# A change to a kernel

A Trainium2 kernel in Tile. Each change is traced through the code before it is run; then its result is given, and at the end why.

## The inputs

From the reference program:

~~~python
D_MODEL = 1024
BATCH = 1
SEQ = 1024
DEPTH = 1
DEC_BATCH = 1
DEC_SEQ = 32
PAST_LEN = 512
CHUNK = 64
D_MIX = D_MODEL
D_CONV = D_MIX // 2
D_RET = D_MIX - D_CONV
N_RET_HEADS = 4
HEAD_DIM = D_RET // N_RET_HEADS
CONV_WIDTH = 31
D_FF = 2816
ROPE_THETA = 10000.0
EPS = 1e-6
D_IN = 2 * D_CONV + 4 * D_RET
kernel_name = "hybrid_conformer_retention_stream_step"
_first_inputs = setup_inputs
_narrow_inputs = setup_inputs
~~~

The reference program's inputs, by name, type and shape:

~~~text
x_prompt: float32 [1, 1024, 1024]
x_sample: float32 [1, 32, 1024]
state_conv: float32 [1, 1, 30, 512]
state_ret: float32 [1, 1, 4, 128, 128]
ffn1_norm_pre: float32 [1, 1024]
ffn1_w_gate: float32 [1, 1024, 2816]
ffn1_w_up: float32 [1, 1024, 2816]
ffn1_w_down: float32 [1, 2816, 1024]
ffn1_norm_post: float32 [1, 1024]
mix_norm_pre: float32 [1, 1024]
w_in: float32 [1, 1024, 3072]
conv_w: float32 [1, 31, 512]
conv_b: float32 [1, 512]
conv_ln_g: float32 [1, 512]
conv_ln_b: float32 [1, 512]
ret_gn_g: float32 [1, 512]
w_out: float32 [1, 1024, 1024]
mix_norm_post: float32 [1, 1024]
ffn2_norm_pre: float32 [1, 1024]
ffn2_w_gate: float32 [1, 1024, 2816]
ffn2_w_up: float32 [1, 1024, 2816]
ffn2_w_down: float32 [1, 2816, 1024]
ffn2_norm_post: float32 [1, 1024]
~~~

## The kernel

This version passes the check below.

~~~python
import heapq
from contextlib import ExitStack
import numpy as np
import concourse.bass as bass
import concourse.tile as tile
from concourse import mybir
from concourse._compat import with_exitstack
F32 = mybir.dt.float32
F32R = mybir.dt.float32r
AF = mybir.ActivationFunctionType
ALU = mybir.AluOpType
P = 128
D = 1024
KD = D // P
FF = 2816
NF = FF // P
TS = 32
TP = 1024
T = TS + TP
PAST = 512
CH = [(0, 416), (416, 384), (800, 256)]
RCH = [[(0, TS), (32, P), (160, P), (288, P)], [(0, P), (128, P), (256, P)], [(0, P), (128, P)]]
GAP = 30
LCH = [(0, 446), (446, 384), (830, 256)]
LGR = [[(0, P), (128, P), (256, P), (384, 62)], RCH[1], RCH[2]]
NCV = 4
CW = 31
H = 4
EPS = 1e-6
GROUPS = [[0, 1, 2], [3, 4, 5], [6, 7, 8], [9, 10, 11], [12, 13, 14], [15, 16, 17], [18, 19], [20, 21]]
GAMMA = [1.0 - 2.0 ** (-5 - h) for h in range(H)]
VEC = {}
_o = 0
for _n, _w in (("f1pre", 8), ("f1post", 8), ("mpre", 8), ("mpost", 8), ("f2pre", 8), ("f2post", 8),
               ("cw", NCV * CW), ("cb", NCV), ("lg", NCV), ("lb", NCV), ("gn", H), ("zc", H), ("ex", H)):
    VEC[_n] = _o
    _o += _w
NVEC = _o
TB = 4
NWL = 7
TAP = 1.5
RT = (2.5, 6.0, 1.0, 4.0)
@with_exitstack
def layer_kernel(ctx: ExitStack, tc: tile.TileContext, a: dict, o: dict):
    nc = tc.nc
    PS = bass.MemoryType.PSUM
    cst = ctx.enter_context(tc.tile_pool(name="cst", bufs=1))
    wsp = ctx.enter_context(tc.tile_pool(name="wsp", bufs=6))
    raw = ctx.enter_context(tc.tile_pool(name="raw", bufs=2))
    yp = ctx.enter_context(tc.tile_pool(name="yp", bufs=1))
    act = ctx.enter_context(tc.tile_pool(name="act", bufs=17))
    tmp = ctx.enter_context(tc.tile_pool(name="tmp", bufs=2))
    sml = ctx.enter_context(tc.tile_pool(name="sml", bufs=2))
    psm = ctx.enter_context(tc.tile_pool(name="psm", bufs=4, space=PS))
    pss = ctx.enter_context(tc.tile_pool(name="pss", bufs=2, space=PS))
    drm = ctx.enter_context(tc.tile_pool(name="drm", bufs=1, space=bass.MemoryType.DRAM))
    vec = cst.tile([P, NVEC], F32, name="vec")
    idn = cst.tile([P, P], F32, name="idn")
    idh = cst.tile([P, P], F32, name="idh")
    one = cst.tile([P, P], F32, name="one")
    mhalf = cst.tile([P, 4], F32, name="mhalf")
    on512 = cst.tile([P, P], F32, name="on512")
    rcol = [cst.tile([P, 4], F32, name=f"rcol{c}") for c in range(len(CH))]
    rbc = [cst.tile([P, n], F32, name=f"rbc{c}") for c, (_, n) in enumerate(CH)]
    uid = [0]
    def nm(s):
        uid[0] += 1
        return f"{s}_{uid[0]}"
    now = [0.0]
    pend = []
    def later(dt, fn):
        uid[0] += 1
        heapq.heappush(pend, (now[0] + dt, uid[0], fn))
    def advance(dt):
        now[0] += dt
        while pend and pend[0][0] <= now[0]:
            heapq.heappop(pend)[2]()
    def step():
        t, _, fn = heapq.heappop(pend)
        now[0] = max(now[0], t)
        fn()
    def flush():
        while pend:
            step()
    def col(name, i):
        return vec[:, VEC[name] + i:VEC[name] + i + 1]
    def weight(src, eng=None):
        r = raw.tile([P, KD, P], F32, name=nm("raw"), tag="raw")
        nc.sync.dma_start(out=r, in_=src.rearrange("p (k c) -> p k c", k=KD))
        hi = wsp.tile([P, KD, P], F32R, name=nm("whi"), tag="wh")
        lo = wsp.tile([P, KD, P], F32R, name=nm("wlo"), tag="wl")
        nc.scalar.activation(hi, r, AF.Copy)
        (eng or nc.gpsimd).tensor_tensor(lo, r, hi, ALU.subtract)
        return hi, lo
    def xtile(c, dt, s):
        return act.tile([P, CH[c][1]], dt, name=nm(s), tag=f"x{c}")
    def ttile(n, s, tag="t"):
        return tmp.tile([P, LCH[0][1]], F32, name=nm(s), tag=tag, bufs=TB if tag == "t" else 1 if tag == "dg" else 2)[:, :n]
    def gemm(ps, wx):
        last = len(wx) - 1
        n = ps.shape[1]
        for i, ((wh, wl), (xh, xl)) in enumerate(wx):
            nc.tensor.matmul(ps, wh, xh, start=i == 0, stop=False)
            nc.tensor.matmul(ps, wh, xl, start=False, stop=False)
            nc.tensor.matmul(ps, wl, xh, start=False, stop=i == last)
            advance(3 * (n / 2400 + 0.0025))
    def ytile(c, k, s):
        return yp.tile([P, CH[c][1]], F32, name=nm(s), tag=f"y{c}_{k}")
    def proj(c, w, xn, s):
        while len(xn[c]) < KD or None in xn[c]:
            step()
        p = mmt(CH[c][1], s)
        gemm(p, [((w[0][:, k], w[1][:, k]), xn[c][k]) for k in range(KD)])
        return p
    def mmt(n, s):
        return psm.tile([P, 512], F32, name=nm(s), tag="mm")[:, :n]
    def stt(n, s, tag="st"):
        return pss.tile([P, 512], F32, name=nm(s), tag=tag)[:, :n]
    def norm(ss, n, groups, inv, ident, done, rpre=None, rout=None, dt=(1.0, 2.5)):
        def first():
            m = len(groups)
            sp = stt(4, "sp")
            for j, (r0, w) in enumerate(groups):
                e = min(r0 + P, n)
                nc.tensor.matmul(sp[:e - r0, j:j + 1], ss[:, r0:e], one[:, 0:1], start=True, stop=True)
            full = [(P, 0, m)] if min(w for _, w in groups[-1:]) == P else [(P, 0, m - 1), (groups[-1][1], m - 1, m)]
            v = sml.tile([P, 4], F32, name=nm("v"), tag="v")
            r = rout if rout is not None else sml.tile([P, 4], F32, name=nm("r"), tag="r")
            for w, j0, j1 in full:
                vv, ss_, rr = v[:w, j0:j1], sp[:w, j0:j1], r[:w, j0:j1]
                if rpre is not None:
                    rp = rpre[:w, j0:j1]
                    t = sml.tile([P, 4], F32, name=nm("v2"), tag="v2")[:w, j0:j1]
                    nc.vector.tensor_tensor(t, ss_, rp, ALU.mult)
                    nc.vector.tensor_tensor(t, t, rp, ALU.mult)
                    ss_ = t
                nc.vector.tensor_scalar(vv, ss_, inv, EPS, ALU.mult, ALU.add)
                nc.gpsimd.tensor_tensor(rr, vv, mhalf[:w, j0:j1], ALU.pow)
                if rpre is not None:
                    nc.vector.tensor_tensor(rr, rr, rp, ALU.mult)
            dg = ttile(n, "dg", "dg")
            runs = []
            for j, (r0, w) in enumerate(groups):
                if runs and runs[-1][2] == w:
                    runs[-1][3] += 1
                else:
                    runs.append([j, r0, w, 1])
            for j, r0, w, k in runs:
                nc.vector.tensor_tensor(
                    dg[:w, r0:r0 + k * w].rearrange("p (j i) -> p j i", j=k),
                    ident[:w, None, :w].to_broadcast([w, k, w]),
                    r[:w, j:j + k, None].to_broadcast([w, k, w]),
                    ALU.mult,
                )
            def second():
                bc = stt(n, "bc", "op")
                for _, r0, w, k in runs:
                    nc.tensor.matmul(bc[:, r0:r0 + k * w], one[:w, :], dg[:w, r0:r0 + k * w], start=True, stop=True)
                done(bc)
            later(dt[1], second)
        later(dt[0], first)
    def square(s, t, n):
        if s is None:
            s = ttile(n, "ss", "ss")
            nc.scalar.activation(s, t, AF.Square)
        else:
            q = ttile(n, "sq")
            nc.scalar.activation(q, t, AF.Square)
            nc.vector.tensor_tensor(s, s, q, ALU.add)
        return s
    def split_x(c, xs, g, k):
        hi = xtile(c, F32R, "xh")
        lo = xtile(c, F32R, "xl")
        nc.scalar.activation(hi, xs, AF.Copy, scale=col(g, k))
        nc.vector.scalar_tensor_tensor(lo, xs, col(g, k), hi, ALU.mult, ALU.subtract)
        return hi, lo
    def pre_norm(c, ss):
        n = CH[c][1]
        norm(ss, n, RCH[c], 1.0 / D, idn, lambda bc: nc.scalar.activation(rbc[c], bc, AF.Copy), rout=rcol[c])
    def load_x(c, src):
        o0, n = CH[c]
        xs = []
        for k in range(KD):
            t = xtile(c, F32, "x")
            nc.sync.dma_start(out=t, in_=src[k, :, o0:o0 + n])
            xs.append(t)
        return xs
    def post_norm(c, ss, ys, xs, g, half, dst, gpre, rpre, nxt):
        o0, n = CH[c]
        def done(bc):
            s2 = None
            for k in range(KD):
                nc.vector.scalar_tensor_tensor(ys[k], ys[k], col(g, k), bc, ALU.mult, ALU.mult)
                (nc.vector if gpre is None and k % 2 else nc.gpsimd).tensor_tensor(xs[k], xs[k], ys[k], ALU.add)
                nc.sync.dma_start(out=dst[k, :, o0:o0 + n], in_=xs[k])
                if gpre:
                    nxt[c].append(split_x(c, xs[k], gpre, k))
                    s2 = square(s2, xs[k], n)
            if gpre:
                pre_norm(c, s2)
        norm(ss, n, RCH[c], 1.0 / D, idh if half else idn, done, rpre=rpre)
    def glu_unit(c, wg, wu, xn, ffp):
        n = CH[c][1]
        pg = proj(c, wg, xn, "pg")
        tg = ttile(n, "tg", "sg")
        nc.vector.tensor_tensor(tg, pg, rbc[c], ALU.mult)
        pu = proj(c, wu, xn, "pu")
        sg = ttile(n, "sg")
        nc.scalar.activation(sg, tg, AF.Silu)
        h32 = ttile(n, "h32")
        nc.vector.tensor_tensor(h32, sg, pu, ALU.mult)
        hi = ffp.tile([P, n], F32R, name=nm("hh"), tag=f"hh{c}")
        lo = ffp.tile([P, n], F32R, name=nm("hl"), tag=f"hl{c}")
        nc.scalar.activation(hi, h32, AF.Copy)
        nc.vector.tensor_tensor(lo, h32, hi, ALU.subtract)
        return hi, lo
    def ffn(xn, wgu, wdn, res, gpost, dst, gpre, ffp):
        ys = [[None] * KD for _ in CH]
        nxt = [[] for _ in CH]
        for gi, grp in enumerate(GROUPS):
            hs = {}
            runs = [grp[:2]] + [[f] for f in grp[2:]] if gi == 0 else [[f] for f in grp]
            for run in runs:
                ws = [(weight(wgu[f, 0]), weight(wgu[f, 1])) for f in run]
                for c in range(len(CH)):
                    for f, (wg, wu) in zip(run, ws):
                        hs[f, c] = glu_unit(c, wg, wu, xn, ffp)
            wd = [weight(wdn[f]) for f in grp]
            last = gi == len(GROUPS) - 1
            if last:
                xs = [load_x(c, res) for c in range(len(CH))]
            for c, (o0, n) in enumerate(CH):
                ss = None
                for k in range(KD):
                    pd = mmt(n, "pd")
                    gemm(pd, [((w[0][:, k], w[1][:, k]), hs[f, c]) for f, w in zip(grp, wd)])
                    if gi == 0:
                        ys[c][k] = ytile(c, k, "y")
                        nc.scalar.activation(ys[c][k], pd, AF.Copy)
                    else:
                        nc.vector.tensor_tensor(ys[c][k], ys[c][k], pd, ALU.add)
                    if last:
                        ss = square(ss, ys[c][k], n)
                if last:
                    post_norm(c, ss, ys[c], xs[c], gpost, True, dst, gpre, rcol[c], nxt)
        return nxt
    def mixer(xn, mx):
        W = CW - 1 + TS + CW - 1 + TP
        msk = mx.tile([P, P], F32, name="msk")
        nc.sync.dma_start(out=msk, in_=a["msk"])
        cos, sin = [], []
        for c, (o0, n) in enumerate(CH):
            for lst, k, x in ((cos, 4, "cos"), (sin, 5, "sin")):
                t = ytile(c, k, x)
                nc.sync.dma_start(out=t, in_=a[x][:, o0:o0 + n])
                lst.append(t)
        rv = mx.tile([P, len(CH), 4, H], F32, name="rv")
        ut = []
        for i in range(NCV):
            u = mx.tile([P, W], F32, name=nm("u"), tag="uc", bufs=5)
            nc.sync.dma_start(out=u[:, 0:CW - 1], in_=a["sconv"][:, i, :])
            nc.gpsimd.memset(u[:, CW - 1 + TS:2 * (CW - 1) + TS], 0.0)
            ut.append(u)
        for i0 in (0, 2):
            pair = [(i, weight(a["wb"][i]), weight(a["wa"][i])) for i in (i0, i0 + 1)]
            for c, (o0, n) in enumerate(CH):
                for i, wb, wa in pair:
                    pb = proj(c, wb, xn, "pb")
                    tb = ttile(n, "tb", "sg")
                    nc.vector.tensor_tensor(tb, pb, rbc[c], ALU.mult)
                    pa = proj(c, wa, xn, "pa")
                    sg = ttile(n, "sgm")
                    nc.scalar.activation(sg, tb, AF.Sigmoid)
                    ta = ttile(n, "ta")
                    nc.vector.tensor_tensor(ta, pa, rbc[c], ALU.mult)
                    u = ut[i]
                    if c == 0:
                        nc.gpsimd.tensor_tensor(u[:, CW - 1:CW - 1 + TS], sg[:, :TS], ta[:, :TS], ALU.mult)
                        nc.gpsimd.tensor_tensor(u[:, 2 * (CW - 1) + TS:2 * (CW - 1) + n], sg[:, TS:], ta[:, TS:], ALU.mult)
                    else:
                        nc.gpsimd.tensor_tensor(u[:, 2 * (CW - 1) + o0:2 * (CW - 1) + o0 + n], sg, ta, ALU.mult)
            if i0 == 0:
                for c, (o0, n) in enumerate(CH):
                    nc.gpsimd.tensor_tensor(cos[c], cos[c], rbc[c], ALU.mult)
                    nc.gpsimd.tensor_tensor(sin[c], sin[c], rbc[c], ALU.mult)
                    for j, (_, L) in enumerate(RCH[c]):
                        nc.vector.tensor_scalar(rv[:L, c, j], vec[:L, VEC["zc"]:VEC["zc"] + H], rcol[c][:L, j:j + 1], None, ALU.mult)
        cv = []
        def conv():
            for i in range(NCV):
                u = ut[i]
                nc.sync.dma_start(out=o["convs"][:, i, :], in_=u[:, TS:TS + CW - 1])
                nc.sync.dma_start(out=o["convp"][:, i, :], in_=u[:, W - (CW - 1):])
                cc = mx.tile([P, W], F32, name=nm("cv"), tag="uc", bufs=5)[:, :W - (CW - 1)]
                w = VEC["cw"] + i * CW
                m = W - (CW - 1)
                nc.vector.tensor_scalar(cc, u[:, 0:m], vec[:, w:w + 1], col("cb", i), ALU.mult, ALU.add)
                yield
                for j in range(1, CW):
                    nc.vector.scalar_tensor_tensor(cc, u[:, j:j + m], vec[:, w + j:w + j + 1], cc, ALU.mult, ALU.add)
                    yield
                cv.append(cc)
        taps = conv()
        def tap():
            if next(taps, 0) is None:
                later(TAP, tap)
        tap()
        r32 = [[None] * len(CH) for _ in range(H)]
        S = {}
        cr = [[None] * KD for _ in CH]
        def retain(h, c, j, r0, L, t):
            smp = L == TS
            o0 = CH[c][0]
            q, k, v = (t[x][:, r0:r0 + L] for x in "qkv")
            def first():
                kp = stt(P, "kp")
                nc.tensor.transpose(kp[:L], k, idn)
                sp = stt(L, "spp")
                nc.tensor.matmul(sp[:L], k, q, start=True, stop=True)
                kt = sml.tile([P, P], F32, name=nm("kt"), tag="kt")
                nc.scalar.activation(kt[:L], kp[:L], AF.Copy, scale=float(GAMMA[h] ** L))
                vp = stt(P, "vp")
                nc.tensor.transpose(vp[:L], v, idn)
                vt = sml.tile([P, P], F32, name=nm("vt"), tag="vt")
                nc.scalar.activation(vt[:L], vp[:L], AF.Copy, scale=rv[:L, c, j, h:h + 1])
                sm = sml.tile([P, P], F32, name=nm("sm"), tag="sm")
                nc.vector.tensor_tensor(sm[:L, :L], sp[:L], msk[:L, :L], ALU.mult)
                later(RT[0], lambda: second(kt, vt, sm))
            def second(kt, vt, sm):
                if smp:
                    R = sml.tile([P, P], F32, name=nm("st0"), tag="st0", bufs=1)
                    nc.sync.dma_start(out=R, in_=a["sret"][:, h, :])
                else:
                    R = S.get(h)
                up = stt(P, "up")
                nc.tensor.matmul(up, kt[:L], vt[:L], start=True, stop=True)
                op = stt(P, "op", "op")
                nc.tensor.matmul(op[:L], sm[:L, :L], vt[:L], start=True, stop=R is None)
                if R is not None:
                    nc.tensor.matmul(op[:L], q, R, start=False, stop=True)
                Sn = sml.tile([P, P], F32, name=nm("S"), tag="S", bufs=3)
                if R is None:
                    nc.scalar.activation(Sn, up, AF.Copy)
                else:
                    nc.vector.scalar_tensor_tensor(Sn, R, float(GAMMA[h] ** L), up, ALU.mult, ALU.add)
                if smp:
                    nc.sync.dma_start(out=o["rets"][:, h, :], in_=Sn)
                else:
                    S[h] = Sn
                    if o0 + r0 + L == T:
                        nc.sync.dma_start(out=o["retp"][:, h, :], in_=Sn)
                bs = sml.tile([P, 6], F32, name=nm("bs"), tag="bs")
                mv = sml.tile([P, 2], F32, name=nm("mv"), tag="mv")
                nc.vector.bn_stats(bs[:L], op[:L])
                nc.vector.bn_aggr(mv[:L], bs[:L])
                rs = sml.tile([P, 2], F32, name=nm("rs"), tag="rs")
                nc.vector.tensor_scalar(rs[:L, 0:1], mv[:L, 1:2], vec[:L, VEC["ex"] + h:VEC["ex"] + h + 1], None, ALU.add)
                nc.gpsimd.tensor_tensor(rs[:L, 1:2], rs[:L, 0:1], mhalf[:L, 0:1], ALU.pow)
                on = sml.tile([P, P], F32, name=nm("on"), tag="on")
                nc.vector.tensor_scalar(on[:L], op[:L], mv[:L, 0:1], rs[:L, 1:2], ALU.subtract, ALU.mult)
                later(RT[1], lambda: third(on))
            def third(on):
                rp = stt(L, "rp")
                nc.tensor.transpose(rp, on[:L], idn[:L, :L])
                if r32[h][c] is None:
                    r32[h][c] = ytile(c, h, "r32")
                r = r32[h][c][:, r0:r0 + L]
                nc.vector.scalar_tensor_tensor(r, rp, col("gn", h), t["g"][:, r0:r0 + L], ALU.mult, ALU.mult)
                if j == len(RCH[c]) - 1 and h == H - 1:
                    for hh in range(H):
                        n = CH[c][1]
                        hi = xtile(c, F32R, "rh")
                        lo = xtile(c, F32R, "rl")
                        nc.scalar.activation(hi, r32[hh][c], AF.Copy)
                        nc.vector.tensor_tensor(lo, r32[hh][c], hi, ALU.subtract)
                        cr[c][NCV + hh] = (hi, lo)
            later(RT[2] + RT[3] * j, first)
        def conv_norm(c):
            l0, n = LCH[c]
            cs = [cv[i][:, l0:l0 + n] for i in range(NCV)]
            s = ttile(n, "cs", "ss")
            nc.gpsimd.tensor_tensor(s, cs[0], cs[1], ALU.add)
            nc.gpsimd.tensor_tensor(s, s, cs[2], ALU.add)
            nc.gpsimd.tensor_tensor(s, s, cs[3], ALU.add)
            def mean():
                mb = stt(n, "mb", "op")
                nc.tensor.matmul(mb, on512, s, start=True, stop=True)
                s2 = None
                for i in range(NCV):
                    nc.vector.tensor_tensor(cs[i], cs[i], mb, ALU.subtract)
                    s2 = square(s2, cs[i], n)
                norm(s2, n, LGR[c], 1.0 / (NCV * P), idn, scale)
            def scale(bc):
                for i in range(NCV):
                    cn = ttile(n, "cn")
                    nc.vector.tensor_tensor(cn, cs[i], bc, ALU.mult)
                    nc.scalar.activation(cn, cn, AF.Silu, scale=col("lg", i), bias=col("lb", i))
                    hi = xtile(c, F32R, "ch")
                    lo = xtile(c, F32R, "cl")
                    for d0, s0, m in ([(0, 0, TS), (TS, TS + GAP, n - TS - GAP)] if c == 0 else [(0, 0, n)]):
                        nc.scalar.activation(hi[:, d0:d0 + m], cn[:, s0:s0 + m], AF.Copy)
                        nc.vector.tensor_tensor(lo[:, d0:d0 + m], cn[:, s0:s0 + m], hi[:, d0:d0 + m], ALU.subtract)
                    cr[c][i] = (hi, lo)
            later(2.5, mean)
        for h in range(H):
            w = {x: weight(a["w" + x][h]) for x in "qkvg"}
            for c, (o0, n) in enumerate(CH):
                ts_ = {}
                for x in "qkvg":
                    p = proj(c, w[x], xn, "p" + x)
                    t = mx.tile([P, CH[0][1]], F32, name=nm(x), tag=x, bufs=2)[:, :n] if x in "qk" else ytile(c, 6 if x == "v" else 7, x)
                    if x in "qk":
                        sw = ttile(n, "sw")
                        nc.scalar.activation(sw[0:64], p[64:128], AF.Copy)
                        nc.scalar.activation(sw[64:128], p[0:64], AF.Copy)
                        nc.vector.tensor_tensor(t, p, cos[c], ALU.mult)
                        nc.gpsimd.tensor_tensor(sw, sw, sin[c], ALU.mult)
                        nc.gpsimd.tensor_tensor(t, t, sw, ALU.add)
                    elif x == "v":
                        nc.scalar.activation(t, p, AF.Copy)
                    else:
                        nc.vector.tensor_tensor(t, p, rbc[c], ALU.mult)
                        nc.scalar.activation(t, t, AF.Silu)
                    ts_[x] = t
                for j, (r0, L) in enumerate(RCH[c]):
                    retain(h, c, j, r0, L, ts_)
                if h == H - 1:
                    for _ in taps:
                        pass
                    conv_norm(c)
        return cr
    def out_proj(cr, res, gpost, dst, gpre):
        nxt = [[] for _ in CH]
        xs = {}
        ys = [[] for _ in CH]
        for cs in ((0, 1), (2,)):
            ss = {c: None for c in cs}
            for k0 in range(0, KD, 2):
                ws = [weight(a["wo"][k]) for k in (k0, k0 + 1)]
                for c in cs:
                    n = CH[c][1]
                    for k, w in enumerate(ws, k0):
                        p = proj(c, w, cr, "po")
                        y = ytile(c, k, "y")
                        nc.scalar.activation(y, p, AF.Copy)
                        ys[c].append(y)
                        ss[c] = square(ss[c], y, n)
            for c in cs:
                xs[c] = load_x(c, res)
                post_norm(c, ss[c], ys[c], xs[c], gpost, False, dst, gpre, None, nxt)
        return nxt
    x1 = drm.tile([KD, P, T], F32, name="x1")
    x2 = drm.tile([KD, P, T], F32, name="x2")
    with tc.manual_schedule(engines={mybir.EngineType.PE}):
        nc.sync.dma_start(out=vec, in_=a["vec"])
        xs = [load_x(c, a["x"]) for c in range(len(CH))]
        nc.sync.dma_start(out=idn, in_=a["idn"])
        nc.vector.memset(one, 1.0)
        nc.vector.memset(mhalf, -0.5)
        nc.vector.memset(on512, 1.0 / (NCV * P))
        nc.vector.tensor_scalar(idh, idn, 0.5, None, ALU.mult)
        xn = [[split_x(c, xs[c][k], "f1pre", k) for k in range(KD)] for c in range(len(CH))]
        for c in range(len(CH)):
            ss = None
            for k in range(KD):
                ss = square(ss, xs[c][k], CH[c][1])
            pre_norm(c, ss)
        with tc.tile_pool(name="ff1", bufs=3) as ffp:
            xn = ffn(xn, a["wgu1"], a["wd1"], a["x"], "f1post", x1, "mpre", ffp)
        with tc.tile_pool(name="mx", bufs=1) as mx:
            xn = out_proj(mixer(xn, mx), x1, "mpost", x2, "f2pre")
        with tc.tile_pool(name="ff2", bufs=3) as ffp:
            ffn(xn, a["wgu2"], a["wd2"], x2, "f2post", o["y"], None, ffp)
            flush()
def constants():
    half = P // 2
    pos = np.concatenate([np.arange(PAST, PAST + TS), np.arange(TP)]).astype(np.float32)
    inv = (np.float64(10000.0) ** (-np.arange(half) / half)).astype(np.float32)
    ang = (pos[None, :] * inv[:, None]).astype(np.float32).astype(np.float64)
    cos, sin = np.cos(ang), np.sin(ang)
    s = P ** -0.5
    g = np.array(GAMMA)
    i = np.arange(P)
    msk = i[None, :] >= i[:, None]
    zc = s * g[None, :] ** (-(i[:, None] + 1.0))
    ex = EPS * g[None, :] ** (-2.0 * (i[:, None] + 1.0))
    f = lambda v: np.ascontiguousarray(v, dtype=np.float32)
    return dict(
        cos=f(np.concatenate([cos, cos])), sin=f(np.concatenate([-sin, sin])),
        msk=f(msk), idn=f(np.eye(P)),
    ), f(np.concatenate([zc, ex], axis=1))
def kernel(**inputs):
    import concourse.bacc as bacc
    from concourse.bass_utils import run_bass_kernel_spmd
    w = {k: np.asarray(v) for k, v in inputs.items()}
    def tiles(m):
        kk, nn = m.shape[0] // P, m.shape[1] // P
        return np.ascontiguousarray(m.reshape(kk, P, nn, P).transpose(2, 1, 0, 3)).reshape(nn, P, kk * P)
    def cols(v):
        return v.reshape(-1, P).T
    arrays, tails = constants()
    x = np.concatenate([w["x_sample"][0], w["x_prompt"][0]], axis=0)
    arrays["x"] = np.ascontiguousarray(x.T).reshape(KD, P, T)
    for i in ("1", "2"):
        arrays["wgu" + i] = np.stack([tiles(w[f"ffn{i}_w_gate"][0]), tiles(w[f"ffn{i}_w_up"][0])], axis=1)
        arrays["wd" + i] = np.ascontiguousarray(w[f"ffn{i}_w_down"][0]).reshape(NF, P, D)
    win = tiles(w["w_in"][0])
    for n, j in (("wa", 0), ("wb", 4), ("wq", 8), ("wk", 12), ("wv", 16), ("wg", 20)):
        arrays[n] = np.ascontiguousarray(win[j:j + 4])
    arrays["wo"] = tiles(w["w_out"][0])
    arrays["sconv"] = np.ascontiguousarray(w["state_conv"][0, 0].T.reshape(NCV, P, CW - 1).transpose(1, 0, 2))
    arrays["sret"] = np.ascontiguousarray(w["state_ret"][0, 0].transpose(1, 0, 2))
    arrays["vec"] = np.ascontiguousarray(np.concatenate(
        [cols(w[n][0]) for n in ("ffn1_norm_pre", "ffn1_norm_post", "mix_norm_pre", "mix_norm_post", "ffn2_norm_pre", "ffn2_norm_post")]
        + [w["conv_w"][0].T.reshape(NCV, P, CW).transpose(1, 0, 2).reshape(P, NCV * CW)]
        + [cols(w[n][0]) for n in ("conv_b", "conv_ln_g", "conv_ln_b", "ret_gn_g")] + [tails], axis=1))
    nc = bacc.Bacc("TRN2", target_bir_lowering=False, num_devices=1, dynamic_dma_scratch_size=1024)
    ins = {k: nc.dram_tensor("in_" + k, v.shape, mybir.dt.from_np(v.dtype), kind="ExternalInput").ap() for k, v in arrays.items()}
    shapes = {"y": (KD, P, T), "convp": (P, NCV, CW - 1), "convs": (P, NCV, CW - 1), "retp": (P, H, P), "rets": (P, H, P)}
    outs = {k: nc.dram_tensor("out_" + k, s, F32, kind="ExternalOutput").ap() for k, s in shapes.items()}
    with tile.TileContext(nc) as tc:
        layer_kernel(tc, ins, outs)
    r = run_bass_kernel_spmd(nc, [{"in_" + k: v for k, v in arrays.items()}], core_ids=[0]).results[0]
    y = r["out_y"].reshape(D, T).T
    conv = lambda v: v.transpose(2, 1, 0).reshape(1, 1, CW - 1, NCV * P)
    ret = lambda v: v.transpose(1, 0, 2)[None, None]
    return (np.ascontiguousarray(y[None, TS:]), np.ascontiguousarray(y[None, :TS]), conv(r["out_convp"]), ret(r["out_retp"]),
            conv(r["out_convs"]), ret(r["out_rets"]))
~~~

## The check

Each version is built for the chip and then run in the instruction-level simulator with its race detector on. The run must end, and the outputs must be finite and agree with the reference within bounds. A version can fail by a data race, a semaphore race, a deadlock, NaN or inf, wrong values, a read of memory that it has not written, or a refusal by the build. The simulator fills memory that was never written with NaN and refuses most reads of bytes that still belong to an earlier tile. Tile gives a tile its slot at its first write; tiles of one tag take their slots in the order in which the code first writes them, while other ready work may be reordered; a deadlock over slots is found when the kernel is built. The race detector takes semaphore waits and drains, with what follows from them, as order. Queue order serves between TensorE's matmuls and transposes, except in the row-tile case below; on another engine it does not order a compute instruction's write after an earlier compute instruction's read, whatever the distance. It also counts as data races, when nothing orders them, two engines on one PSUM bank and 32-partition quadrant, reads included; two matmuls from different row tiles of one tiling mode into one bank and quadrant; and two Pool instructions in which different Q7 cores both read or both write the same 16 partitions, the cores being counted from each operand's start partition. A wait on an engine's compute instruction covers its earlier compute instructions. Most reads of SBUF or PSUM bytes last written under another tensor's name are refused, padding included.

## Change 1, to the kernel above

~~~diff
--- before.py
+++ after.py
@@ -27,7 +27,6 @@
 CW = 31
 H = 4
 EPS = 1e-6
-GROUPS = [[0, 1, 2], [3, 4, 5], [6, 7, 8], [9, 10, 11], [12, 13, 14], [15, 16, 17], [18, 19], [20, 21]]
 GAMMA = [1.0 - 2.0 ** (-5 - h) for h in range(H)]
 VEC = {}
 _o = 0
@@ -39,7 +38,9 @@
 TB = 4
 NWL = 7
 TAP = 1.5
-RT = (2.5, 6.0, 1.0, 4.0)
+RT = (3.0, 8.0, 1.0, 4.0)
+PN = (11.0, 12.0, 9.0)
+GROUPS = [[0, 1], [2, 3], [4, 5, 6], [7, 8, 9], [10, 11, 12], [13, 14, 15], [16, 17, 18], [19, 20, 21]]
 @with_exitstack
 def layer_kernel(ctx: ExitStack, tc: tile.TileContext, a: dict, o: dict):
     nc = tc.nc
@@ -82,27 +83,40 @@
     def flush():
         while pend:
             step()
+    ready = [False] * len(CH)
+    waiting = [[] for _ in CH]
+    def scaled(c, fn):
+        if ready[c]:
+            fn()
+        else:
+            waiting[c].append(fn)
     def col(name, i):
         return vec[:, VEC[name] + i:VEC[name] + i + 1]
-    def weight(src, eng=None):
+    def weight(src, eng=None, pieces=1):
         r = raw.tile([P, KD, P], F32, name=nm("raw"), tag="raw")
-        nc.sync.dma_start(out=r, in_=src.rearrange("p (k c) -> p k c", k=KD))
         hi = wsp.tile([P, KD, P], F32R, name=nm("whi"), tag="wh")
         lo = wsp.tile([P, KD, P], F32R, name=nm("wlo"), tag="wl")
-        nc.scalar.activation(hi, r, AF.Copy)
-        (eng or nc.gpsimd).tensor_tensor(lo, r, hi, ALU.subtract)
+        s, m = src.rearrange("p (k c) -> p k c", k=KD), KD // pieces
+        def piece(i):
+            e = slice(i * m, (i + 1) * m)
+            nc.sync.dma_start(out=r[:, e], in_=s[:, e])
+            nc.scalar.activation(hi[:, e], r[:, e], AF.Copy)
+            (eng or nc.gpsimd).tensor_tensor(lo[:, e], r[:, e], hi[:, e], ALU.subtract)
+        if pieces > 1:
+            return (hi, lo), piece
+        piece(0)
         return hi, lo
     def xtile(c, dt, s):
         return act.tile([P, CH[c][1]], dt, name=nm(s), tag=f"x{c}")
     def ttile(n, s, tag="t"):
         return tmp.tile([P, LCH[0][1]], F32, name=nm(s), tag=tag, bufs=TB if tag == "t" else 1 if tag == "dg" else 2)[:, :n]
-    def gemm(ps, wx):
+    def gemm(ps, wx, start=True, stop=True):
         last = len(wx) - 1
         n = ps.shape[1]
         for i, ((wh, wl), (xh, xl)) in enumerate(wx):
-            nc.tensor.matmul(ps, wh, xh, start=i == 0, stop=False)
+            nc.tensor.matmul(ps, wh, xh, start=start and i == 0, stop=False)
             nc.tensor.matmul(ps, wh, xl, start=False, stop=False)
-            nc.tensor.matmul(ps, wl, xh, start=False, stop=i == last)
+            nc.tensor.matmul(ps, wl, xh, start=False, stop=stop and i == last)
             advance(3 * (n / 2400 + 0.0025))
     def ytile(c, k, s):
         return yp.tile([P, CH[c][1]], F32, name=nm(s), tag=f"y{c}_{k}")
@@ -159,13 +173,15 @@
                 done(bc)
             later(dt[1], second)
         later(dt[0], first)
-    def square(s, t, n):
+    def square(s, t, n, pool=False):
+        q = ttile(n, "ss", "ss") if s is None else ttile(n, "sq")
+        if pool:
+            nc.gpsimd.tensor_tensor(q, t, t, ALU.mult)
+        else:
+            nc.scalar.activation(q, t, AF.Square)
         if s is None:
-            s = ttile(n, "ss", "ss")
-            nc.scalar.activation(s, t, AF.Square)
+            s = q
         else:
-            q = ttile(n, "sq")
-            nc.scalar.activation(q, t, AF.Square)
             nc.vector.tensor_tensor(s, s, q, ALU.add)
         return s
     def split_x(c, xs, g, k):
@@ -174,19 +190,26 @@
         nc.scalar.activation(hi, xs, AF.Copy, scale=col(g, k))
         nc.vector.scalar_tensor_tensor(lo, xs, col(g, k), hi, ALU.mult, ALU.subtract)
         return hi, lo
-    def pre_norm(c, ss):
+    def pre_norm(c, ss, dt=(1.0, 2.5)):
         n = CH[c][1]
-        norm(ss, n, RCH[c], 1.0 / D, idn, lambda bc: nc.scalar.activation(rbc[c], bc, AF.Copy), rout=rcol[c])
-    def load_x(c, src):
+        ready[c] = False
+        def done(bc):
+            nc.scalar.activation(rbc[c], bc, AF.Copy)
+            ready[c] = True
+            while waiting[c]:
+                waiting[c].pop(0)()
+        norm(ss, n, RCH[c], 1.0 / D, idn, done, rout=rcol[c], dt=dt)
+    def load_x(c, src, ks=range(KD), new=None):
         o0, n = CH[c]
         xs = []
-        for k in range(KD):
-            t = xtile(c, F32, "x")
+        for k in ks:
+            t = new(c, k, "x") if new else xtile(c, F32, "x")
             nc.sync.dma_start(out=t, in_=src[k, :, o0:o0 + n])
             xs.append(t)
         return xs
     def post_norm(c, ss, ys, xs, g, half, dst, gpre, rpre, nxt):
         o0, n = CH[c]
+        ready[c] = False
         def done(bc):
             s2 = None
             for k in range(KD):
@@ -197,34 +220,43 @@
                     nxt[c].append(split_x(c, xs[k], gpre, k))
                     s2 = square(s2, xs[k], n)
             if gpre:
-                pre_norm(c, s2)
+                pre_norm(c, s2, (PN[c], 2.5))
         norm(ss, n, RCH[c], 1.0 / D, idh if half else idn, done, rpre=rpre)
-    def glu_unit(c, wg, wu, xn, ffp):
+    def glu_unit(c, wg, wu, xn, ffp, out, interleave=False):
         n = CH[c][1]
-        pg = proj(c, wg, xn, "pg")
-        tg = ttile(n, "tg", "sg")
-        nc.vector.tensor_tensor(tg, pg, rbc[c], ALU.mult)
-        pu = proj(c, wu, xn, "pu")
-        sg = ttile(n, "sg")
-        nc.scalar.activation(sg, tg, AF.Silu)
-        h32 = ttile(n, "h32")
-        nc.vector.tensor_tensor(h32, sg, pu, ALU.mult)
-        hi = ffp.tile([P, n], F32R, name=nm("hh"), tag=f"hh{c}")
-        lo = ffp.tile([P, n], F32R, name=nm("hl"), tag=f"hl{c}")
-        nc.scalar.activation(hi, h32, AF.Copy)
-        nc.vector.tensor_tensor(lo, h32, hi, ALU.subtract)
-        return hi, lo
-    def ffn(xn, wgu, wdn, res, gpost, dst, gpre, ffp):
+        if interleave:
+            pg, pu = mmt(n, "pg"), mmt(n, "pu")
+            for k in range(KD):
+                for ps, w in ((pg, wg), (pu, wu)):
+                    gemm(ps, [((w[0][:, k], w[1][:, k]), xn[c][k])], k == 0, k == KD - 1)
+        else:
+            pg = proj(c, wg, xn, "pg")
+            pu = proj(c, wu, xn, "pu")
+        def finish():
+            tg = ttile(n, "tg", "sg")
+            nc.vector.tensor_tensor(tg, pg, rbc[c], ALU.mult)
+            sg = ttile(n, "sg")
+            nc.scalar.activation(sg, tg, AF.Silu)
+            h32 = ttile(n, "h32")
+            nc.vector.tensor_tensor(h32, sg, pu, ALU.mult)
+            hi = ffp.tile([P, n], F32R, name=nm("hh"), tag=f"hh{c}")
+            lo = ffp.tile([P, n], F32R, name=nm("hl"), tag=f"hl{c}")
+            nc.scalar.activation(hi, h32, AF.Copy)
+            nc.vector.tensor_tensor(lo, h32, hi, ALU.subtract)
+            out[c] = (hi, lo)
+        scaled(c, finish)
+    def ffn(xn, wgu, wdn, res, gpost, dst, gpre, ffp, ws=None, order=(0, 1, 2)):
         ys = [[None] * KD for _ in CH]
         nxt = [[] for _ in CH]
         for gi, grp in enumerate(GROUPS):
             hs = {}
             runs = [grp[:2]] + [[f] for f in grp[2:]] if gi == 0 else [[f] for f in grp]
             for run in runs:
-                ws = [(weight(wgu[f, 0]), weight(wgu[f, 1])) for f in run]
-                for c in range(len(CH)):
+                ws = ws or [(weight(wgu[f, 0]), weight(wgu[f, 1])) for f in run]
+                for c in order:
                     for f, (wg, wu) in zip(run, ws):
-                        hs[f, c] = glu_unit(c, wg, wu, xn, ffp)
+                        glu_unit(c, wg, wu, xn, ffp, hs.setdefault(f, {}), c == order[0] and f == run[0] and order[0] != 0)
+                ws, order = None, range(len(CH))
             wd = [weight(wdn[f]) for f in grp]
             last = gi == len(GROUPS) - 1
             if last:
@@ -233,7 +265,7 @@
                 ss = None
                 for k in range(KD):
                     pd = mmt(n, "pd")
-                    gemm(pd, [((w[0][:, k], w[1][:, k]), hs[f, c]) for f, w in zip(grp, wd)])
+                    gemm(pd, [((w[0][:, k], w[1][:, k]), hs[f][c]) for f, w in zip(grp, wd)])
                     if gi == 0:
                         ys[c][k] = ytile(c, k, "y")
                         nc.scalar.activation(ys[c][k], pd, AF.Copy)
@@ -261,24 +293,27 @@
             nc.sync.dma_start(out=u[:, 0:CW - 1], in_=a["sconv"][:, i, :])
             nc.gpsimd.memset(u[:, CW - 1 + TS:2 * (CW - 1) + TS], 0.0)
             ut.append(u)
+        def glu(c, i, pb, pa):
+            o0, n = CH[c]
+            tb = ttile(n, "tb", "sg")
+            nc.vector.tensor_tensor(tb, pb, rbc[c], ALU.mult)
+            sg = ttile(n, "sgm")
+            nc.scalar.activation(sg, tb, AF.Sigmoid)
+            ta = ttile(n, "ta")
+            nc.vector.tensor_tensor(ta, pa, rbc[c], ALU.mult)
+            u = ut[i]
+            if c == 0:
+                nc.gpsimd.tensor_tensor(u[:, CW - 1:CW - 1 + TS], sg[:, :TS], ta[:, :TS], ALU.mult)
+                nc.gpsimd.tensor_tensor(u[:, 2 * (CW - 1) + TS:2 * (CW - 1) + n], sg[:, TS:], ta[:, TS:], ALU.mult)
+            else:
+                nc.gpsimd.tensor_tensor(u[:, 2 * (CW - 1) + o0:2 * (CW - 1) + o0 + n], sg, ta, ALU.mult)
         for i0 in (0, 2):
             pair = [(i, weight(a["wb"][i]), weight(a["wa"][i])) for i in (i0, i0 + 1)]
             for c, (o0, n) in enumerate(CH):
                 for i, wb, wa in pair:
                     pb = proj(c, wb, xn, "pb")
-                    tb = ttile(n, "tb", "sg")
-                    nc.vector.tensor_tensor(tb, pb, rbc[c], ALU.mult)
                     pa = proj(c, wa, xn, "pa")
-                    sg = ttile(n, "sgm")
-                    nc.scalar.activation(sg, tb, AF.Sigmoid)
-                    ta = ttile(n, "ta")
-                    nc.vector.tensor_tensor(ta, pa, rbc[c], ALU.mult)
-                    u = ut[i]
-                    if c == 0:
-                        nc.gpsimd.tensor_tensor(u[:, CW - 1:CW - 1 + TS], sg[:, :TS], ta[:, :TS], ALU.mult)
-                        nc.gpsimd.tensor_tensor(u[:, 2 * (CW - 1) + TS:2 * (CW - 1) + n], sg[:, TS:], ta[:, TS:], ALU.mult)
-                    else:
-                        nc.gpsimd.tensor_tensor(u[:, 2 * (CW - 1) + o0:2 * (CW - 1) + o0 + n], sg, ta, ALU.mult)
+                    scaled(c, lambda c=c, i=i, pb=pb, pa=pa: glu(c, i, pb, pa))
             if i0 == 0:
                 for c, (o0, n) in enumerate(CH):
                     nc.gpsimd.tensor_tensor(cos[c], cos[c], rbc[c], ALU.mult)
@@ -453,20 +488,34 @@
     x2 = drm.tile([KD, P, T], F32, name="x2")
     with tc.manual_schedule(engines={mybir.EngineType.PE}):
         nc.sync.dma_start(out=vec, in_=a["vec"])
-        xs = [load_x(c, a["x"]) for c in range(len(CH))]
-        nc.sync.dma_start(out=idn, in_=a["idn"])
         nc.vector.memset(one, 1.0)
         nc.vector.memset(mhalf, -0.5)
         nc.vector.memset(on512, 1.0 / (NCV * P))
+        xn = [None] * len(CH)
+        first = [weight(a["wgu1"][0, 0], pieces=2), weight(a["wgu1"][0, 1], nc.vector, 2)]
+        c = 2
+        xs, xn[c] = [], []
+        for i in range(2):
+            for _, piece in first:
+                piece(i)
+            ks = range(i * KD // 2, (i + 1) * KD // 2)
+            xs += load_x(c, a["x"], ks, ytile)
+            xn[c] += [split_x(c, xs[k], "f1pre", k) for k in ks]
+        nc.sync.dma_start(out=idn, in_=a["idn"])
         nc.vector.tensor_scalar(idh, idn, 0.5, None, ALU.mult)
-        xn = [[split_x(c, xs[c][k], "f1pre", k) for k in range(KD)] for c in range(len(CH))]
-        for c in range(len(CH)):
+        ws = [tuple(w for w, _ in first), (weight(a["wgu1"][1, 0], nc.vector), weight(a["wgu1"][1, 1]))]
+        def stat(c, xs, dt):
             ss = None
             for k in range(KD):
-                ss = square(ss, xs[c][k], CH[c][1])
-            pre_norm(c, ss)
+                ss = square(ss, xs[k], CH[c][1])
+            pre_norm(c, ss, dt)
+        later(3.0, lambda x=xs: stat(2, x, (3.5, 2.0)))
+        for c, dt in ((0, 18.0), (1, 32.0)):
+            xs = load_x(c, a["x"], new=ytile)
+            xn[c] = [split_x(c, xs[k], "f1pre", k) for k in range(KD)]
+            later(dt - 4.0, lambda c=c, x=xs: stat(c, x, (4.0, 2.0)))
         with tc.tile_pool(name="ff1", bufs=3) as ffp:
-            xn = ffn(xn, a["wgu1"], a["wd1"], a["x"], "f1post", x1, "mpre", ffp)
+            xn = ffn(xn, a["wgu1"], a["wd1"], a["x"], "f1post", x1, "mpre", ffp, ws, (2, 0, 1))
         with tc.tile_pool(name="mx", bufs=1) as mx:
             xn = out_proj(mixer(xn, mx), x1, "mpost", x2, "f2pre")
         with tc.tile_pool(name="ff2", bufs=3) as ffp:
~~~

### Trace

1. The diff in order, without judgement.
   - `GROUPS` becomes two pairs followed by six triples. `RT` becomes (3.0, 8.0, 1.0, 4.0), and `PN` is new.
   - `ready`, `waiting` and `scaled` defer Python emission until `rbc[c]` has been emitted.
   - `weight` may split its DMA, ACT copy and subtract into pieces (tags raw, wh, wl).
   - `gemm` takes start and stop. `square` takes a `pool` flag that no call sets.
   - `pre_norm` sets `ready` and runs the waiters. `load_x` can use `ytile`. `post_norm` delays `pre_norm` by `PN[c]`.
   - `glu_unit` and mixer `glu` hold both PSUM tiles (tag mm, 4 slots) until `scaled` runs.
   - `ffn` takes `ws` and `order`, and `hs` becomes nested.
   - Startup loads x into y tags and delays `stat`.

2. Startup writes. With pieces=2, `e` is k 0..3 and then 4..7, so all 8 k of hi and lo are written before any matmul is traced. Raw has 2 slots. The third raw waits for the first, whose reads all come from pieces already traced. There are 4 wh and 4 wl tiles, then 2 for `wd`, which makes 6 slots. `vec` is loaded before `split_x`. `idn` and `idh` are written before any `norm`, since `stat` is queued. `lambda x=xs` binds the list. Every byte has a writer under its own name.

3. Interleaved accumulation. `pg` and `pu` are separate 512-column tiles, so separate banks. k=0 carries start once on `pg` and once on `pu`; k=7 carries stop. The Trainium skill says a start clears only its own bank × quadrants, so alternating the two groups is harmless.

4. Can x in the y tags block `ys`? One proj takes 24(n/2400+0.0025): 4.22, 3.90 or 2.62 us for c=0, 1, 2. With order (2,0,1), group 0 covers c=2 at 0–10.5, c=0 at 10.5–27.4 and c=1 at 27.4–43. The `stat` calls run at 3, 14 and 28, all before the first `ys` write after 43. The last x readers precede it.

5. Do the held mm tiles starve the PE? Ready times are 8.5 (6.5+2), 20 and 34.
   - c=2 holds pg0, pu0, pg1 and pu1 up to 10.5; the finishes are emitted at 8.5 and 10.5, before c=0 asks for a fifth slot.
   - c=0 holds two tiles at 18.9 and takes a third; its finish is emitted at 20.
   - c=1 becomes ready at 34, inside its first unit, which ends at 35.2.

   The norm matmuls that each finish needs are earlier on PE than the matmul that reuses a slot. No cycle.

6. Mixer entry, with time 0 at the end of c=0's last down projection. Down takes 11.7 for c=1 and 7.86 for c=2, so ffn ends at 19.56. `rbc[0]` comes at 1+2.5+11+2.5=17. `rbc[1]` comes at 11.7+18.5=30.2, against c=1 starting at 36.5. `rbc[2]` comes at 19.56+15=34.56, against c=2 starting at 52. So `cos[c] * rbc[c]` and `rv`, which lack `scaled`, still read new values at about 62.6. Correction: `PN[1]`=12 gives 11.7+3.5+12+2.5=29.7; the conclusion stands.

7. Tag ss (2 slots) at that boundary: ss0, ss1, s2_0 at 3.5, ss2 at about 12.68, s2_1 at 15.2, s2_2 at 23. s2_0 takes ss0's slot, freed at 1. ss2 takes ss1's, freed by the PE matmul at 12.7. s2_1 takes s2_0's, freed at 14.5. Tag dg (1 slot): post1 holds it 12.7–15.2 while pre0 asks at 14.5. PE reaches `second` of post1 without needing pre0's dg, so it drains.

8. The same tag in `out_proj` is tighter. Post0 and post1 start at 0; c=2 projections run 0–21. ss2 is first written after 2.62 and held to 22. s2_0 starts at 3.5 and is held to its norm's `first` at 14.5 (formerly 4.5). s2_1, also emitted at 3.5, finds both slots taken for 11 us. Does PE need anything behind s2_1 before 14.5?
   - The `sq` tiles of c=1, k=1..4 fill tag t's 4 slots, and their adds wait. Squares for c=2 queue after them, but they read y, not PSUM.
   - x1 has 17 slots. xs uses 8, and hi and lo want 16; xs1..xs4 are released by their squares, and a late lo waits. Only ffn2 reads those.
   - PE needs weight copies and `nc.scalar.activation(y, p, AF.Copy)`, which frees mm. Both are ready ACT work outside the blocked tags, and ready work may be reordered ahead of the waiting square. An ACT order fixed to the code would stop PE before 14.5, but slot waiting does not fix it.
   - s2_0's own squares precede c=1's in tag t.

   PE therefore reaches 14.5, s2_0 is released, s2_1 fills, and pre1's `first` at 15.5 follows. No cycle, though this depends on that reordering.

9. ffn2 entry: rbc0 is ready at 17 and rbc1 at 18, before 21. rbc2 comes at 36, against c=2 starting at 53.5. `order[0]` is 0, so no interleave and `proj` waits for `xn`.

10. `RT`. With firsts at 1+4j, second comes 3 later and third 8 after that. `on` has 2 slots: c0 j2 wants one at 12, as third(j0) falls due at 12 plus rounding. At c2 j0 (base2+4), the slots belong to c1 j1 (third at base2+5.5) and c1 j2, so the write waits about 1.5 us. PE gets to that third using an already written `on`. The held op bank leaves one; the next op-tag allocation is conv's bc near base2+6, which takes the other. Tag q: c0's last read is second(j3) at 16, and c2's q is written near 18.2. c1's q is last read at base1+12, and the next write is at 14.7. g is reused about 43 us later.

11. Remaining operands. The subtract on `nc.vector` is SBUF to SBUF, both inputs starting at partition 0. Tag hh has 3 slots, which suffice for groups of at most 3. `hs[f][c]` is filled before the down loop in every group, because every chunk is ready by then. Tile sizes and pools do not grow.

12. Forecast: the riskiest new access is s2_1 in `out_proj`, a tile waiting 11 us for the slot of s2_0. It is closed by s2_0's reader sitting on PE ahead of everything depending on s2_1, with the mm evacuations free to pass. Data values follow the same arithmetic, with deferred reads of `rbc` guarded or late enough. A pass is expected, with a slot deadlock as the residual risk.

Verdict before the run: it passes the check (chance of passing: 76 in 100).

### Result

The version passed the check.

## Why change 1 passed

A near version read memory that it had not written, or went out of bounds:

~~~text
RuntimeError: Attempt to read data for sbuf tensor rbc2_95 (id: 17) accessed memory that's uninitialized
~~~

From that version to this one (the hunks that bear on the fault; 5 others are left out):

~~~diff
--- before.py
+++ after.py
@@ -84,4 +84,11 @@
         while pend:
             step()
+    ready = [False] * len(CH)
+    waiting = [[] for _ in CH]
+    def scaled(c, fn):
+        if ready[c]:
+            fn()
+        else:
+            waiting[c].append(fn)
     def col(name, i):
         return vec[:, VEC[name] + i:VEC[name] + i + 1]
@@ -186,5 +193,11 @@
     def pre_norm(c, ss, dt=(1.0, 2.5)):
         n = CH[c][1]
-        norm(ss, n, RCH[c], 1.0 / D, idn, lambda bc: nc.scalar.activation(rbc[c], bc, AF.Copy), rout=rcol[c], dt=dt)
+        ready[c] = False
+        def done(bc):
+            nc.scalar.activation(rbc[c], bc, AF.Copy)
+            ready[c] = True
+            while waiting[c]:
+                waiting[c].pop(0)()
+        norm(ss, n, RCH[c], 1.0 / D, idn, done, rout=rcol[c], dt=dt)
     def load_x(c, src, ks=range(KD), new=None):
         o0, n = CH[c]
@@ -209,5 +223,5 @@
                 pre_norm(c, s2, (PN[c], 2.5))
         norm(ss, n, RCH[c], 1.0 / D, idh if half else idn, done, rpre=rpre)
-    def glu_unit(c, wg, wu, xn, ffp, interleave=False):
+    def glu_unit(c, wg, wu, xn, ffp, out, interleave=False):
         n = CH[c][1]
         if interleave:
@@ -218,17 +232,18 @@
         else:
             pg = proj(c, wg, xn, "pg")
-        tg = ttile(n, "tg", "sg")
-        nc.vector.tensor_tensor(tg, pg, rbc[c], ALU.mult)
-        if not interleave:
             pu = proj(c, wu, xn, "pu")
-        sg = ttile(n, "sg")
-        nc.scalar.activation(sg, tg, AF.Silu)
-        h32 = ttile(n, "h32")
-        nc.vector.tensor_tensor(h32, sg, pu, ALU.mult)
-        hi = ffp.tile([P, n], F32R, name=nm("hh"), tag=f"hh{c}")
-        lo = ffp.tile([P, n], F32R, name=nm("hl"), tag=f"hl{c}")
-        nc.scalar.activation(hi, h32, AF.Copy)
-        nc.vector.tensor_tensor(lo, h32, hi, ALU.subtract)
-        return hi, lo
+        def finish():
+            tg = ttile(n, "tg", "sg")
+            nc.vector.tensor_tensor(tg, pg, rbc[c], ALU.mult)
+            sg = ttile(n, "sg")
+            nc.scalar.activation(sg, tg, AF.Silu)
+            h32 = ttile(n, "h32")
+            nc.vector.tensor_tensor(h32, sg, pu, ALU.mult)
+            hi = ffp.tile([P, n], F32R, name=nm("hh"), tag=f"hh{c}")
+            lo = ffp.tile([P, n], F32R, name=nm("hl"), tag=f"hl{c}")
+            nc.scalar.activation(hi, h32, AF.Copy)
+            nc.vector.tensor_tensor(lo, h32, hi, ALU.subtract)
+            out[c] = (hi, lo)
+        scaled(c, finish)
     def ffn(xn, wgu, wdn, res, gpost, dst, gpre, ffp, ws=None, order=(0, 1, 2)):
         ys = [[None] * KD for _ in CH]
@@ -486,16 +504,15 @@
         nc.sync.dma_start(out=idn, in_=a["idn"])
         nc.vector.tensor_scalar(idh, idn, 0.5, None, ALU.mult)
-        ws = [tuple(w for w, _ in first), (weight(a["wgu1"][1, 0]), weight(a["wgu1"][1, 1]))]
-        ss = None
-        for k in range(KD):
-            ss = square(ss, xs[k], CH[c][1])
-        pre_norm(c, ss, (7.5, 2.0))
-        for c, dt in ((0, 16.0), (1, 30.0)):
-            xs = load_x(c, a["x"], new=ytile)
-            xn[c] = [split_x(c, xs[k], "f1pre", k) for k in range(KD)]
+        ws = [tuple(w for w, _ in first), (weight(a["wgu1"][1, 0], nc.vector), weight(a["wgu1"][1, 1]))]
+        def stat(c, xs, dt):
             ss = None
             for k in range(KD):
                 ss = square(ss, xs[k], CH[c][1])
-            pre_norm(c, ss, (dt, 2.0))
+            pre_norm(c, ss, dt)
+        later(3.0, lambda x=xs: stat(2, x, (3.5, 2.0)))
+        for c, dt in ((0, 18.0), (1, 32.0)):
+            xs = load_x(c, a["x"], new=ytile)
+            xn[c] = [split_x(c, xs[k], "f1pre", k) for k in range(KD)]
+            later(dt - 4.0, lambda c=c, x=xs: stat(c, x, (4.0, 2.0)))
         with tc.tile_pool(name="ff1", bufs=3) as ffp:
             xn = ffn(xn, a["wgu1"], a["wd1"], a["x"], "f1post", x1, "mpre", ffp, ws, (2, 0, 1))
~~~

The weakest place is the first unit, chunk 2. Its interleaved matmuls occupy 16 × 0.3275 = 5.24 us of the `now` clock, while `rbc[2]` is written only by `done`, due at 3.0 + 3.5 + 2.0 = 8.5 (9.17 once each delay is rounded up to a matmul step). Tile orders a read only after writes already traced, so a multiply by `rbc[c]` emitted at 5.24 would precede its only writer. `scaled(c, finish)` keeps it right: `ready[2]` is still `False`, so `finish` goes to `waiting[2]`, and `done` pops it after tracing the `rbc[c]` write.

The near version shows what this prevents. It called `pre_norm(c, ss, (7.5, 2.0))`, which writes `rbc[2]` no earlier than 9.5, yet emitted `nc.vector.tensor_tensor(tg, pg, rbc[c], ALU.mult)` straight after the matmuls, at 5.24. The message names `rbc2_95` as uninitialized; that `tg` multiply is the likely reader. By count, the second unit's `tg` at 7.86 was early too, as were chunk 0's at 14.7 against 18 and chunk 1's at 31.26 against 32 (not run).

The deciding rule comes from the code (trace order of write and read) and the check's failure by a read of memory that it has not written. Held `pg` and `pu` fit the four `mm` slots.

On a chip. No chip run of this version is shown, and a pass in the simulator leaves that open.

The trace in hindsight. Step 5 decided it: ready times 8.5, 20 and 34 recount as due times (`advance` pops an entry only after a matmul step, so each comes about 0.5 to 1.2 us later), and the finishes follow the `rbc` write within four slots. It did not spell out that the first unit ends at 5.24, before 8.5. Step 6 is false at "30.2" from "18.5": 3.5 + 12 + 2.5 = 18.0 gives 29.7, as that step itself corrects; its "62.6" is 19.56 + 16.88 + 15.6 + 10.48 = 62.52. Step 12 named `s2_1` in `out_proj` as riskiest; the near run points to `rbc2`. The pass settles the slot-deadlock doubts of steps 7, 8 and 10 for this build; step 8 rested on ready ACT work being reordered, which the check's text allows.

To carry over. When a change delays the tracing of a producer by a modelled clock, compare each consumer's trace time with the producer's, first use above all, and confirm that the consumer is emitted after the write, by a guard or because it is late enough. Then count the PSUM slots held meanwhile.
